# A change to a kernel

A Trainium2 kernel in Tile. Each change is traced through the code before it is run; then its result is given, and at the end why.

## The inputs

From the reference program:

~~~python
D_MODEL = 1024
BATCH = 1
SEQ = 1024
DEPTH = 2
CHUNK = 64
N_MIXERS = 2
N_S5_LAYERS = (DEPTH + 1) // 2
N_SGU_LAYERS = DEPTH // 2
BRANCH = D_MODEL
S5_GROUP = 16
S5_GROUPS = BRANCH // S5_GROUP
S5_STATE = 64
SGU_BLOCK = 128
SGU_HEADS = 8
SGU_HEAD_DIM = BRANCH // SGU_HEADS
RMS_EPS = 1e-6
LN_EPS = 1e-5
DT_MIN = 1e-3
DT_MAX = 1e-1
RE_CLIP = -1e-4
kernel_name = "hybrid_s5_gmlp_streaming_trunk"
_first_inputs = setup_inputs
_narrow_inputs = setup_inputs
~~~

The reference program's inputs, by name, type and shape:

~~~text
x: float32 [1, 1024, 1024]
norm_g: float32 [2, 1024]
final_g: float32 [1024]
s5_w_in: float32 [1, 1024, 2048]
s5_A_re: float32 [1, 64, 64]
s5_A_im: float32 [1, 64, 64]
s5_log_dt: float32 [1, 64]
s5_B_re: float32 [1, 64, 64, 16]
s5_B_im: float32 [1, 64, 64, 16]
s5_C_re: float32 [1, 64, 16, 64]
s5_C_im: float32 [1, 64, 16, 64]
s5_D: float32 [1, 1024]
s5_w_glu: float32 [1, 1024, 1024]
s5_b_glu: float32 [1, 1024]
s5_w_out: float32 [1, 1024, 1024]
sgu_w_in: float32 [1, 1024, 3072]
sgu_ln_g: float32 [1, 1024]
sgu_ln_b: float32 [1, 1024]
sgu_w_s: float32 [1, 8, 128, 128]
sgu_b_s: float32 [1, 8, 128]
sgu_w_out: float32 [1, 1024, 1024]
~~~

## The kernel

This version passes the check below.

~~~python
import math
from contextlib import ExitStack
import numpy as np
import concourse.bass as bass
import concourse.tile as tile
from concourse import mybir
from concourse.masks import make_identity
from concourse._compat import with_exitstack
F32 = mybir.dt.float32
F32R = mybir.dt.float32r
I32 = mybir.dt.int32
AF = mybir.ActivationFunctionType
ALU = mybir.AluOpType
PSUM = bass.MemoryType.PSUM
DRAM = bass.MemoryType.DRAM
P = 128
D = 1024
KT = D // P
G = 64
HG = 16
NS = 64
L = 8
NC = D // L
HALF = 512
MAGIC = 12582912.0
FILL = (2, 2, 2, 2, 1)
FILL0 = (1, 1, 1, 1, 1)
WARM = 16
JR = 32
EARLY = 4
RMS_EPS = 1e-6
LN_EPS = 1e-5
RE_CLIP = -1e-4
def split_const(value, bits, parts):
    out = []
    rest = value
    for _ in range(parts - 1):
        e = math.floor(math.log2(abs(rest)))
        q = 2.0 ** (e - bits + 1)
        c = math.floor(rest / q) * q
        out.append(c)
        rest -= c
    out.append(float(np.float32(rest)))
    return out
@with_exitstack
def trunk(ctx, tc, x, norm_g, final_g, s5_w_in, A_re, A_im, log_dt, B_re, B_im, C_re, C_im,
          s5_D, w_glu, b_glu, s5_w_out, sgu_w_in, ln_g, ln_b, w_s, b_s, sgu_w_out, out):
    nc = tc.nc
    in_order = [False]
    class Engine:
        def __init__(self, engine):
            self.engine = engine
        def __getattr__(self, name):
            def issue(*args, **kwargs):
                ins = getattr(self.engine, name)(*args, **kwargs)
                return tc.keep_in_program_order(ins) if in_order[0] else ins
            return issue
    V, S, GP, T, Q = (Engine(e) for e in (nc.vector, nc.scalar, nc.gpsimd, nc.tensor, nc.sync))
    x2 = x[0]
    o2 = out[0]
    const = ctx.enter_context(tc.tile_pool(name="const", bufs=1))
    wsp = ctx.enter_context(tc.tile_pool(name="ws", bufs=2))
    stp = ctx.enter_context(tc.tile_pool(name="st", bufs=2))
    smp = ctx.enter_context(tc.tile_pool(name="small", bufs=2))
    psp = ctx.enter_context(tc.tile_pool(name="ps", bufs=1, space=PSUM))
    drp = ctx.enter_context(tc.tile_pool(name="dr", bufs=1, space=DRAM))
    ident = const.tile([P, P], F32, name="ident")
    make_identity(nc, ident)
    banks, bank_n = {"mm": [0, 1, 2, 3], "aux": [4, 5, 6, 7]}, {}
    def bank(kind):
        n = bank_n[kind] = bank_n.get(kind, -1) + 1
        return psp.tile([P, HALF], F32, name=kind, tag=f"bank{banks[kind][n % len(banks[kind])]}")
    def mmps():
        return bank("mm")
    def auxps():
        return bank("aux")
    rawp = []
    raw_n = [0]
    def raw_tile(shape):
        raw_n[0] += 1
        return rawp[raw_n[0] % len(rawp)].tile(shape, F32, name="raw", tag="raw")
    def mm3(ps, a, b, first, last):
        (ah, al), (bh, bl) = a, b
        T.matmul(ps, lhsT=ah, rhs=bh, start=first, stop=False)
        T.matmul(ps, lhsT=ah, rhs=bl, start=False, stop=False)
        T.matmul(ps, lhsT=al, rhs=bh, start=False, stop=last)
    def sub_hi(eng, lo, src, hi):
        eng.tensor_tensor(lo, src, hi.bitcast(F32), ALU.subtract)
    def rsqrt(v, w=1, between=lambda: None):
        y, t, q = (smp.tile([P, w], F32, name=f"rs_{c}{w}") for c in "ytq")
        def square_by_v():
            if w == 1:
                V.scalar_tensor_tensor(t, y, y[:, 0:1], v, ALU.mult, ALU.mult)
            else:
                V.tensor_tensor(t, y, y, ALU.mult)
                between()
                V.tensor_tensor(t, t, v, ALU.mult)
            between()
        V.tensor_scalar(y.bitcast(I32), v.bitcast(I32), -0.5, 1597463007.0, ALU.mult, ALU.add)
        between()
        square_by_v()
        V.scalar_tensor_tensor(y, t, -3.0, y, ALU.add, ALU.mult)
        between()
        square_by_v()
        V.tensor_scalar(q, t, -0.01171875, 0.15625, ALU.mult, ALU.add)
        between()
        V.tensor_tensor(q, q, t, ALU.mult)
        between()
        V.scalar_tensor_tensor(y, q, -0.9375, y, ALU.add, ALU.mult)
        return y
    def load_w(src, col0, lo_eng=None, raw=None):
        if raw is None:
            raw = raw_tile([P, KT, P])
        Q.dma_start(raw, src[:, col0:col0 + P].rearrange("(k p) c -> p k c", p=P))
        hi = wsp.tile([P, KT, P], F32R, name="w_hi", tag="hi")
        lo = wsp.tile([P, KT, P], F32R, name="w_lo", tag="lo")
        S.activation(hi, raw, AF.Copy)
        sub_hi(lo_eng or V, lo, raw, hi)
        return hi, lo
    def project(ps, w, a, half):
        hi, lo = w
        mh, ml = a
        cs = slice(half * HALF, (half + 1) * HALF)
        for k in range(KT):
            mm3(ps, (hi[:, k], lo[:, k]), (mh(k)[:, cs], ml(k)[:, cs]), k == 0, k == KT - 1)
    def load_panel(src, col0, hi, lo, c0, lo_eng=None):
        for kc in range(KT // 2):
            raw = raw_tile([P, 2, HALF])
            Q.dma_start(raw, src[2 * kc * P:2 * (kc + 1) * P, col0:col0 + HALF].rearrange("(k p) c -> p k c", p=P))
            for i in range(2):
                h = hi(2 * kc + i)[:, c0:c0 + HALF]
                S.activation(h, raw[:, i], AF.Copy)
                sub_hi(lo_eng or V, lo(2 * kc + i)[:, c0:c0 + HALF], raw[:, i], h)
    def apply_panel(ps, a, n, hi, lo, c0):
        ahi, alo = a
        ns = slice(n * P, (n + 1) * P)
        for k in range(KT):
            mm3(ps, (ahi(k, ns), alo(k, ns)), (hi(k)[:, c0:c0 + HALF], lo(k)[:, c0:c0 + HALF]), k == 0, k == KT - 1)
    def cmul(eng, orr, oi, ar, ai, br, bi, t):
        eng.tensor_tensor(orr, ar, br, ALU.mult)
        eng.tensor_tensor(t, ai, bi, ALU.mult)
        eng.tensor_tensor(orr, orr, t, ALU.subtract)
        eng.tensor_tensor(oi, ar, bi, ALU.mult)
        eng.tensor_tensor(t, ai, br, ALU.mult)
        eng.tensor_tensor(oi, oi, t, ALU.add)
    A = ctx.enter_context(tc.tile_pool(name="A", bufs=1))
    ahi = A.tile([P, KT, D], F32R, name="ahi")
    alo = A.tile([P, KT, D], F32R, name="alo")
    def a_hi(k):
        return ahi[:, k]
    def a_lo(k):
        return alo[:, k]
    a_ops = (a_hi, a_lo)
    g0 = const.tile([P, KT], F32, name="g0")
    bglu = const.tile([P, KT], F32, name="bglu")
    rb = const.tile([P, D], F32, name="rb")
    rawp.append(ctx.enter_context(tc.tile_pool(name="raw1", bufs=1, side="right")))
    held_cm = tc.tile_pool(name="held", bufs=1)
    held = held_cm.__enter__()
    per_cm = tc.tile_pool(name="per", bufs=1, side="right")
    per = per_cm.__enter__()
    tmp_cm = tc.tile_pool(name="ptmp", bufs=1, side="right")
    ptmp = tmp_cm.__enter__()
    xp_cm = tc.tile_pool(name="xp", bufs=1, side="right")
    xp = xp_cm.__enter__()
    n_tmp = [0]
    def tmp(shape=(P, G), dt=F32):
        n_tmp[0] += 1
        return ptmp.tile(list(shape), dt, name=f"t{n_tmp[0]}")
    z_d = [drp.tile([P, D], F32, name=f"z_d{i}") for i in range(8)]
    x1_d = [drp.tile([P, D], F32, name=f"x1_d{i}") for i in range(8)]
    u_d = [drp.tile([8, HG, L, NC], F32, name=f"u_d{i}") for i in range(8)]
    y_d = [drp.tile([8, L, HG, NC], F32, name=f"y_d{i}") for i in range(8)]
    t_d = [drp.tile([4, HG, L, P], F32, name=f"t_d{i}") for i in range(16)]
    xh = [xp.tile([P, 4, D], F32, name=f"xh{h}") for h in range(2)]
    ones = xp.tile([P, P], F32, name="ones")
    cnat = xp.tile([P, KT, 3, NS], F32, name="cnat")
    junk = xp.tile([P, D], F32, name="junk")
    anat = tmp((G, 4, NS))
    ldt, ar, ai = tmp(), tmp(), tmp()
    bn, bs, ca, cb = (per.tile([P, G, HG], F32, name=c) for c in ("bn", "bs", "ca", "cb"))
    lp = per.tile([P, 2, G, L + 1], F32, name="lp")
    mu = per.tile([P, 2, G, L], F32, name="mu")
    ph = per.tile([P, 2, 64, 17], F32, name="ph")
    dskip = held.tile([P, 16], F32, name="dskip")
    kpad = [held.tile([P, (2 * L - 1) * HG], F32, name=f"kpad{i}") for i in range(2)]
    eyej = held.tile([P, HG], F32, name="eyej")
    ea = held.tile([P, 2, G], F32, name="ea")
    br, bi = (held.tile([P, G], F32, name=c) for c in ("br", "bi"))
    b0p = [held.tile([P, 8, JR], F32, name=f"b0_{i}") for i in range(2)]
    b0t = held.tile([P, 8, HG], F32, name="b0t")
    def load_x(half, b0, b1, c0, c1):
        Q.dma_start(xh[half][:, b0:b1, c0:c1],
                    x2[half * HALF + b0 * P:half * HALF + b1 * P, c0:c1].rearrange("(b p) c -> p b c", p=P))
    def load_b():
        Q.dma_start(bn[0:NS], B_re[0].rearrange("g p h -> p g h"))
        Q.dma_start(bn[NS:P], B_im[0].rearrange("g p h -> p g h"))
    def load_c():
        for i, src in enumerate((C_re, C_im, C_re)):
            Q.dma_start(cnat[:, :, i], src[0].rearrange("g h p -> (g h) p").rearrange("(t r) p -> r t p", r=P))
        Q.dma_start(bs[0:NS], bn[NS:P])
        Q.dma_start(bs[NS:P], bn[0:NS])
    def load_small():
        for i in range(4):
            Q.dma_start(dskip[i * JR:i * JR + HG], s5_D[0].rearrange("(u g j) -> g j u", g=4, j=HG)[i])
        Q.dma_start(bglu, b_glu[0].rearrange("(k p) -> p k", p=P))
    x_ps = {}
    def x_turn(half, k):
        ps = x_ps[half, k] = auxps()
        for b in range(4):
            T.transpose(ps[:, b * P:(b + 1) * P], xh[half][:, b, k * P:(k + 1) * P], ident)
    def x_hi(half, k):
        S.activation(ahi[:, k, half * HALF:(half + 1) * HALF], x_ps[half, k], AF.Copy, scale=g0[:, k:k + 1])
    def x_lo(half, k):
        hs = slice(half * HALF, (half + 1) * HALF)
        V.scalar_tensor_tensor(alo[:, k, hs], x_ps[half, k], g0[:, k:k + 1], ahi[:, k, hs].bitcast(F32),
                               ALU.mult, ALU.subtract)
    ss, xv = xp.tile([P, KT], F32, name="ss"), xp.tile([P, KT], F32, name="v")
    def x_square(n):
        S.activation(junk, xh[n // 4][:, n % 4], AF.Square, accum_out=ss[:, n:n + 1])
    def x_scale(half, r):
        drs = [xp.tile([P, P], F32, name="dr", tag=f"dr{b}") for b in range(4)]
        for b in range(4):
            S.activation(drs[b], ident, AF.Copy, scale=r[:, b:b + 1])
        return drs
    def x_factor(half, drs):
        ps = auxps()
        for b in range(4):
            T.matmul(ps[:, b * P:(b + 1) * P], lhsT=ones, rhs=drs[b], start=True, stop=True)
        S.activation(rb[:, half * HALF:(half + 1) * HALF], ps, AF.Copy)
    def x_var(half):
        hs = slice(half * 4, half * 4 + 4)
        ts(xv[:, hs], ss[:, hs], 1.0 / D, RMS_EPS, ALU.mult, ALU.add)
        return xv[:, hs]
    in_w, in_st, in_ps, in_raw = {}, {}, {}, {}
    def w_load(i, raw=None):
        src, col = (s5_w_in[0], i * P) if i < 16 else (w_glu[0], 0)
        in_raw[i] = raw_tile([P, KT, P]) if raw is None else raw
        Q.dma_start(in_raw[i], src[:, col:col + P].rearrange("(k p) c -> p k c", p=P))
    def w_split(i, eng):
        hi = wsp.tile([P, KT, P], F32R, name="w_hi", tag="hi")
        lo = wsp.tile([P, KT, P], F32R, name="w_lo", tag="lo")
        S.activation(hi, in_raw[i], AF.Copy)
        sub_hi(eng, lo, in_raw[i], hi)
        in_w[i] = hi, lo
    def in_mm(i, half, ks, between=lambda: None):
        if ks[0] == 0:
            in_ps[i, half] = mmps()
        hi, lo = in_w[i]
        cs = slice(half * HALF, (half + 1) * HALF)
        ps = in_ps[i, half]
        for k in ks:
            T.matmul(ps, lhsT=hi[:, k], rhs=ahi[:, k, cs], start=k == 0, stop=False)
            T.matmul(ps, lhsT=hi[:, k], rhs=alo[:, k, cs], start=False, stop=False)
        between()
        for k in ks:
            T.matmul(ps, lhsT=lo[:, k], rhs=ahi[:, k, cs], start=False, stop=k == KT - 1)
    def in_out(i, half):
        if half == 0:
            in_st[i] = stp.tile([P, D], F32, name="stage", tag="st")
        st, ps = in_st[i], in_ps[i, half]
        hs = slice(half * HALF, (half + 1) * HALF)
        if i < 8:
            V.tensor_tensor(st.rearrange("p (m c) -> p m c", m=L)[:, ::-1, half * 64:(half + 1) * 64],
                            ps.rearrange("p (c m) -> p m c", m=L), rb[:, hs].rearrange("p (c m) -> p m c", m=L), ALU.mult)
        else:
            V.tensor_tensor(st[:, hs], ps, rb[:, hs], ALU.mult)
    def in_store(i):
        if i < 8:
            Q.dma_start(u_d[i].rearrange("g j m c -> (g j) (m c)"), in_st[i])
        else:
            Q.dma_start(z_d[i - 8], in_st[i])
    ts, stt, tt = V.tensor_scalar, V.scalar_tensor_tensor, V.tensor_tensor
    sg, sgn = tmp((P, 1)), tmp((P, 1))
    dt = tmp()
    sh2 = (P, 2 * G)
    cth, sth = tmp(sh2), tmp(sh2)
    def both(*chains):
        chains = list(chains)
        while chains:
            for c in list(chains):
                try:
                    next(c)
                    yield
                except StopIteration:
                    chains.remove(c)
    def exp(out_, x_, shape):
        xc, n, r, q = tmp(shape), tmp(shape), tmp(shape), tmp(shape)
        ki = tmp(shape, I32)
        l2 = split_const(math.log(2.0), 12, 2)
        yield ts(xc, x_, -100.0, 88.0, ALU.max, ALU.min)
        yield ts(n, xc, 1.0 / math.log(2.0), MAGIC, ALU.mult, ALU.add)
        yield ts(n, n, MAGIC, None, ALU.subtract)
        yield stt(r, n, -l2[0], xc, ALU.mult, ALU.add)
        yield stt(r, n, -l2[1], r, ALU.mult, ALU.add)
        yield ts(q, r, 1.9875691500e-4, None, ALU.mult)
        for i, c in enumerate((1.3981999507e-3, 8.3334519073e-3, 4.1665795894e-2, 1.6666665459e-1, 5.0000001201e-1, 1.0)):
            yield stt(q, q, c, r, ALU.add, ALU.mult)
            if i == 1:
                yield ts(n, n, 127.0, 0.0, ALU.add, ALU.max)
            if i == 2:
                yield ts(ki, n, 254.0, 8388608.0, ALU.min, ALU.mult)
        yield stt(out_, q, 1.0, ki.bitcast(F32), ALU.add, ALU.mult)
    def decay():
        aa = tmp((P, 2, G))
        yield tt(aa[:, 0], ar, dt, ALU.mult)
        yield ts(aa[:, 1], aa[:, 0], float(L), None, ALU.mult)
        yield from exp(ea, aa, (P, 2, G))
    def angles():
        th, n, nh, nl, r, m, q, cn, sn, r2, sv, cv = (tmp(sh2) for _ in range(12))
        yield tt(th[:, 0:G], ai, dt, ALU.mult)
        tv = th[:, 0:G].rearrange("p (b u g) -> p b u g", u=2, g=4)
        for i, f in ((0, float(L)), (1, float(16 * L))):
            for u in range(2):
                us_ = slice(u * NS, (u + 1) * NS)
                yield ts(th[us_, G + 32 * i:G + 32 * (i + 1)].rearrange("p (b g) -> p b g", g=4), tv[us_, :, u], f, None,
                         ALU.mult)
        yield ts(n, th, 2.0 / math.pi, MAGIC, ALU.mult, ALU.add)
        yield ts(n, n, MAGIC, None, ALU.subtract)
        yield ts(nh, n, 1.0 / 2048.0, MAGIC, ALU.mult, ALU.add)
        yield ts(nh, nh, MAGIC, 2048.0, ALU.subtract, ALU.mult)
        yield tt(nl, n, nh, ALU.subtract)
        def rest():
            src = th
            for c in split_const(math.pi / 2.0, 12, 3):
                yield stt(r, nh, -c, src, ALU.mult, ALU.add)
                yield stt(r, nl, -c, r, ALU.mult, ALU.add)
                src = r
            yield tt(r2, r, r, ALU.mult)
        def quadrant():
            yield ts(q, n, 0.25, -0.375, ALU.mult, ALU.add)
            yield ts(q, q, MAGIC, None, ALU.add)
            yield ts(q, q, MAGIC, None, ALU.subtract)
            yield stt(m, q, -4.0, n, ALU.mult, ALU.add)
            yield ts(cn, m, 2.0, None, ALU.subtract)
            yield ts(sn, m, 1.0, None, ALU.subtract)
            yield stt(cn, cn, -1.0, cn, ALU.mult, ALU.max)
            yield stt(sn, sn, -1.0, sn, ALU.mult, ALU.max)
            yield ts(cn, cn, 1.0, None, ALU.subtract)
            yield ts(sn, sn, -1.0, 1.0, ALU.mult, ALU.add)
        def sine():
            yield ts(sv, r2, -1.9515295891e-4, None, ALU.mult)
            for c in (8.3321608736e-3, -1.6666654611e-1):
                yield stt(sv, sv, c, r2, ALU.add, ALU.mult)
            yield stt(sv, sv, 1.0, r, ALU.add, ALU.mult)
        def cosine():
            yield ts(cv, r2, 2.443315711809948e-5, None, ALU.mult)
            for c in (-1.388731625493765e-3, 4.166664568298827e-2, -0.5):
                yield stt(cv, cv, c, r2, ALU.add, ALU.mult)
            yield ts(cv, cv, 1.0, None, ALU.add)
        yield from both(rest(), quadrant())
        yield from both(sine(), cosine())
        yield tt(cth, cn, cv, ALU.mult)
        yield tt(nh, sn, sv, ALU.mult)
        yield tt(sth, sn, cv, ALU.mult)
        yield tt(nl, cn, sv, ALU.mult)
        yield tt(cth, cth, nh, ALU.subtract)
        yield tt(sth, sth, nl, ALU.add)
    def vmul(orr, oi, ar_, ai_, br_, bi_, t, t2):
        yield tt(orr, ar_, br_, ALU.mult)
        yield tt(t, ai_, bi_, ALU.mult)
        yield tt(oi, ar_, bi_, ALU.mult)
        yield tt(t2, ai_, br_, ALU.mult)
        yield tt(orr, orr, t, ALU.subtract)
        yield tt(oi, oi, t2, ALU.add)
    def powers():
        l1r, l1i = lp[:, 0, :, 1], lp[:, 1, :, 1]
        tb, tc_ = tmp((P, G, L)), tmp((P, G, L))
        yield tt(l1r, ea[:, 0], cth[:, 0:G], ALU.mult)
        yield tt(l1i, ea[:, 0], sth[:, 0:G], ALU.mult)
        def beta():
            den, nr, t1, t2 = tmp(), tmp(), tmp(), tmp()
            yield tt(den, ar, ar, ALU.mult)
            yield tt(t1, ai, ai, ALU.mult)
            yield ts(nr, l1r, 1.0, None, ALU.subtract)
            yield tt(den, den, t1, ALU.add)
            yield tt(br, nr, ar, ALU.mult)
            yield V.reciprocal(den, den)
            yield tt(t2, l1i, ai, ALU.mult)
            yield tt(bi, l1i, ar, ALU.mult)
            yield tt(t1, nr, ai, ALU.mult)
            yield tt(br, br, t2, ALU.add)
            yield tt(bi, bi, t1, ALU.subtract)
            yield tt(br, br, den, ALU.mult)
            yield GP.tensor_tensor(bi, bi, den, ALU.mult)
        def lam():
            for k in (1, 2, 4):
                sh = [P, G, k]
                yield from vmul(lp[:, 0, :, k + 1:2 * k + 1], lp[:, 1, :, k + 1:2 * k + 1],
                                lp[:, 0, :, 1:k + 1], lp[:, 1, :, 1:k + 1],
                                lp[:, 0, :, k:k + 1].broadcast_to(sh), lp[:, 1, :, k:k + 1].broadcast_to(sh),
                                tb[:, :, 0:k], tc_[:, :, 0:k])
        yield from both(beta(), lam())
        sh = [P, G, L]
        yield from vmul(mu[:, 0], mu[:, 1], lp[:, 0, :, 1:], lp[:, 1, :, 1:], br.unsqueeze(2).broadcast_to(sh),
                        bi.unsqueeze(2).broadcast_to(sh), tb, tc_)
    def phases():
        te = xp.tile([P, 64, 8], F32, name="te")
        for i, a in ((0, cth), (1, sth)):
            GP.tensor_copy(ph[:, i, :, 1:2], a[:, G:2 * G].unsqueeze(2))
        for k, n in ((1, 64), (2, 64), (4, 64), (8, 32)):
            cmul(GP, ph[:, 0, 0:n, k + 1:2 * k + 1], ph[:, 1, 0:n, k + 1:2 * k + 1],
                 ph[:, 0, 0:n, 1:k + 1], ph[:, 1, 0:n, 1:k + 1],
                 ph[:, 0, 0:n, k:k + 1].broadcast_to([P, n, k]), ph[:, 1, 0:n, k:k + 1].broadcast_to([P, n, k]),
                 te[:, 0:n, 0:k])
    def make_b0(b):
        gs = slice(b * 8, (b + 1) * 8)
        shb = [P, 8, HG]
        bv = b0p[b % 2][:, :, 0:HG]
        GP.tensor_tensor(bv, br[:, gs].unsqueeze(2).broadcast_to(shb), bn[:, gs], ALU.mult)
        GP.tensor_tensor(b0t, bi[:, gs].unsqueeze(2).broadcast_to(shb), bs[:, gs], ALU.mult)
        GP.tensor_tensor(bv, bv, b0t, ALU.add)
    def c_turn(q):
        for dst, off in ((ca, 0), (cb, NS)):
            ps = auxps()
            for i in range(4):
                T.transpose(ps[:, i * P:(i + 1) * P],
                            cnat[:, q * 4 + i].rearrange("p a b -> p (a b)")[:, off:off + P], ident)
            dv = dst[:, q * 32:(q + 1) * 32].rearrange("p g h -> p (g h)")
            if off == 0:
                S.activation(dv, ps, AF.Copy, scale=sg[:, 0:1])
            else:
                S.activation(dv, ps, AF.Copy, scale=-1.0)
    UG = 4
    U4 = [P, UG, NC]
    NB = {"wn": 2, "xn": 5, "wt": 3, "e": 2, "cs": 3, "ysb": 1, "hh": 2, "traw": 3, "us": 4}
    tabs, wns, wts, xns, css, tts, us, hhs, gqs, rots, s1s, ggs, out_ps = ({} for _ in range(13))
    pool = {}
    def unit_tile(shape, name):
        return pool["wk"].tile(shape, F32, name=name, bufs=NB.get(name, 2))
    def tab_ops(b):
        e = pool["gen"].tile([P, 2, UG, 8, 16], F32, name="e", bufs=NB["e"])
        t = pool["gen"].tile([P, UG, 8, 16], F32, name="et")
        sh = [P, UG, 8, 16]
        b_r, b_i = (ph[:, i, b * UG:(b + 1) * UG, 0:16].unsqueeze(2).broadcast_to(sh) for i in range(2))
        a_r, a_i = (ph[:, i, 32 + b * UG:32 + (b + 1) * UG, 0:8].unsqueeze(3).broadcast_to(sh) for i in range(2))
        tabs[b] = e.rearrange("p r g a b -> p r g (a b)")
        yield GP.tensor_tensor(e[:, 0], a_r, b_r, ALU.mult)
        yield GP.tensor_tensor(t, a_i, b_i, ALU.mult)
        yield GP.tensor_tensor(e[:, 0], e[:, 0], t, ALU.subtract)
        yield GP.tensor_tensor(e[:, 1], a_r, b_i, ALU.mult)
        yield GP.tensor_tensor(t, a_i, b_r, ALU.mult)
        yield GP.tensor_tensor(e[:, 1], e[:, 1], t, ALU.add)
    def put_powers(b):
        gs = slice(b * 8, (b + 1) * 8)
        gqs[b] = bank("gq")[:, 0:4 * 64].rearrange("p (i r g l) -> p i r g l", i=2, r=2, g=8)
        S.activation(gqs[b][:, 0], lp[:, :, gs, 0:L], AF.Copy)
        S.activation(gqs[b][:, 1], mu[:, :, gs], AF.Copy)
    def gen_ops(u):
        gs = slice(u * UG, (u + 1) * UG)
        os_ = slice((u % 2) * UG, (u % 2) * UG + UG)
        lq, mq = ([gqs[u // 2][:, i, r, os_] for r in range(2)] for i in range(2))
        def outer(dst, ch, pw, first, second):
            sh = list(dst.shape)
            tv = bank("tv").rearrange("p (g a b) -> p g a b", g=UG, a=sh[2])
            pr, pi = (a.unsqueeze(5 - ch).broadcast_to(sh) for a in pw)
            c1, c2 = (a.unsqueeze(ch).broadcast_to(sh) for a in (first, second))
            yield V.tensor_tensor(dst, pr, c1, ALU.mult)
            yield V.tensor_tensor(tv, pi, c2, ALU.mult)
            yield V.tensor_tensor(dst, tv, dst, ALU.add)
        wns[u] = pool["gen"].tile([P, UG, HG, L], F32, name="wn", bufs=NB["wn"])
        yield from outer(wns[u], 3, mq, bn[:, gs], bs[:, gs])
        xns[u] = unit_tile([P, UG, L, HG], "xn")
        yield from outer(xns[u], 2, lq, ca[:, gs], cb[:, gs])
    def w_turn(u):
        ps = wts[u] = auxps()
        for i in range(UG):
            T.transpose(ps[:, i * P:(i + 1) * P], wns[u][:, i].rearrange("p j m -> p (j m)"), ident)
    def w_copy(u):
        wt = unit_tile([P, UG, P], "wt")
        S.activation(wt.rearrange("p g c -> p (g c)"), wts[u], AF.Copy)
        wts[u] = wt
    k_ps = {}
    def k_mm(u):
        o = (u % 2) * UG
        ps = k_ps[u] = auxps()
        for i in range(UG):
            T.matmul(ps[i * JR:(i + 1) * JR, 0:P], lhsT=b0p[u // 2 % 2][:, o + i],
                     rhs=xns[u][:, i].rearrange("p d h -> p (d h)"), start=True, stop=True)
    def k_copy(u):
        S.activation(kpad[u % 2][:, L * HG:], k_ps[u][:, HG:P], AF.Copy)
    def k_skip(u):
        V.scalar_tensor_tensor(kpad[u % 2][:, (L - 1) * HG:L * HG], eyej, dskip[:, u:u + 1], k_ps[u][:, 0:HG],
                               ALU.mult, ALU.add)
    def k_store(u):
        for i in range(UG):
            k_ = kpad[u % 2][i * JR:i * JR + HG]
            Q.dma_start(t_d[u][i], bass.AP(k_.tensor, k_.offset, [k_.ap[0], (HG, L), (1, P)]))
    def load_toep(u):
        tts[u] = unit_tile([P, UG, P], "traw")
        Q.dma_start(tts[u], t_d[u].rearrange("g j m x -> (j m) g x"))
    def load_cs(u):
        r0 = (u % 2) * NS
        css[u] = unit_tile([P, 2, UG, NC], "cs")
        for r in range(2):
            Q.dma_start(css[u][r * NS:(r + 1) * NS], tabs[u // 2][r0:r0 + NS])
    def load_u(u):
        b, o = u // 2, (u % 2) * UG
        us[u] = unit_tile(U4, "us")
        Q.dma_start(us[u], u_d[b][o:o + UG].rearrange("g j m c -> (j m) g c"))
    def in_turn(u):
        ps = bank("rot")
        rots[u] = ps.rearrange("p (g c) -> p g c", g=UG)
        for i in range(UG):
            T.matmul(ps[:, i * P:(i + 1) * P], lhsT=wts[u][:, i], rhs=us[u][:, i], start=True, stop=True)
    def swap_in(u):
        s1 = s1s[u] = unit_tile(U4, "s1")
        S.activation(s1[0:NS], rots[u][NS:P], AF.Copy)
        S.activation(s1[NS:P], rots[u][0:NS], AF.Copy, scale=-1.0)
    def rot_si(u):
        GP.tensor_tensor(s1s[u], s1s[u], css[u][:, 1], ALU.mult)
    def rot_co(u):
        V.tensor_tensor(rots[u], rots[u], css[u][:, 0], ALU.mult)
    def rot_add(u):
        V.tensor_tensor(rots[u], rots[u], s1s[u], ALU.add)
    def scan(u):
        ggs[u] = unit_tile(U4, "gg")
        for i in range(UG):
            g = u * UG + i
            V.tensor_tensor_scan(ggs[u][:, i], ea[:, 1, g:g + 1].to_broadcast([P, NC]), rots[u][:, i], 0.0,
                                 ALU.mult, ALU.add)
    def swap_out(u):
        S.activation(rots[u][0:NS], ggs[u][NS:P], AF.Copy, scale=-1.0)
        S.activation(rots[u][NS:P], ggs[u][0:NS], AF.Copy)
    def back_co(u):
        hhs[u] = unit_tile(U4, "hh")
        GP.tensor_tensor(hhs[u], ggs[u], css[u][:, 0], ALU.mult)
    def back_si(u):
        V.tensor_tensor(rots[u], rots[u], css[u][:, 1], ALU.mult)
    def back_add(u):
        V.tensor_tensor(hhs[u], rots[u], hhs[u], ALU.add)
    def out_mm(u, i):
        if i == 0:
            out_ps[u] = auxps()
        ps = out_ps[u]
        T.matmul(ps[:, i * P:(i + 1) * P], lhsT=tts[u][:, i], rhs=us[u][:, i], start=True, stop=False)
        T.matmul(ps[:, i * P + 1:(i + 1) * P], lhsT=xns[u][:, i].rearrange("p l h -> p (l h)"),
                 rhs=hhs[u][:, i, 0:NC - 1], start=False, stop=True)
    def out_copy(u):
        b, o = u // 2, (u % 2) * UG
        ysb = unit_tile(U4, "ysb")
        S.activation(ysb.rearrange("p g c -> p (g c)"), out_ps[u], AF.Gelu_apprx_tanh)
        S.dma_start(y_d[b][o:o + UG].rearrange("g l h c -> (l h) g c"), ysb)
    b_pool, bh, bl = [], {}, {}
    c_n = [0]
    def ctile(dt=F32, shape=(P, D)):
        c_n[0] += 1
        return b_pool[1].tile(list(shape), dt, name="c", tag=f"c{c_n[0] % 8}")
    def btile(k, kind, dt=F32R, shape=(P, D)):
        return b_pool[0 if kind == "lo" or k < EARLY else 1].tile(list(shape), dt, name=f"{kind}{k}", tag=f"{kind}{k}")
    def b_hi(k):
        return bh[k]
    def b_lo(k):
        return bl[k]
    def by_l(a):
        return a.rearrange("p (l c) -> p l c", l=L // 2)
    def of_frames(a, half):
        return a.rearrange("p (c l) -> p l c", l=L)[:, half * (L // 2):(half + 1) * (L // 2)]
    def load_y(k):
        bl[k] = btile(k, "lo")
        yt = bl[k].bitcast(F32)
        for g in range(8):
            (S if k == KT - 1 and g % 2 else Q).dma_start(yt[g * HG:(g + 1) * HG].rearrange("p (l c) -> p l c", l=L),
                                                          y_d[k][g].rearrange("l h c -> h l c"))
    def y_split(k):
        bh[k] = btile(k, "hi")
        for half in range(2):
            hs = slice(half * HALF, (half + 1) * HALF)
            S.activation(bh[k][:, hs], bl[k][:, hs].bitcast(F32), AF.Copy)
            sub_hi(V, bl[k][:, hs], bl[k][:, hs].bitcast(F32), bh[k][:, hs])
    in_order[0] = True
    warm = smp.tile([P, 1], F32, name="warm")
    GP.memset(warm, 0.0)
    GP.memset(ones, 1.0)
    GP.memset(dskip, 0.0)
    S.dma_start(ldt, log_dt[0].partition_broadcast(P))
    S.dma_start(anat[:, 0], A_re[0])
    S.dma_start(anat[:, 2], A_im[0])
    S.activation(warm, warm, AF.Square)
    raw_x = xp.tile([P, KT, P], F32, name="raw_x")
    Q.dma_start(g0, norm_g[0].rearrange("(k p) -> p k", p=P))
    for b in range(4):
        load_x(0, b, b + 1, 0, HALF)
    w_load(0)
    load_x(0, 0, 2, HALF, D)
    load_x(0, 2, 4, HALF, D)
    w_load(1, raw_x)
    for c in range(2):
        for b in (0, 2):
            load_x(1, b, b + 2, c * HALF, (c + 1) * HALF)
    GP.memset(ph[:, 0, :, 0:1], 1.0)
    GP.memset(ph[:, 1, :, 0:1], 0.0)
    GP.memset(lp[:, 0, :, 0], 1.0)
    GP.memset(lp[:, 1, :, 0], 0.0)
    for kp in kpad:
        GP.memset(kp[:, 0:(L - 1) * HG], 0.0)
    for b0 in b0p:
        GP.memset(b0[:, :, HG:JR], 0.0)
    GP.memset(sg[0:NS], 1.0)
    GP.memset(sg[NS:P], -1.0)
    GP.memset(sgn[0:NS], -1.0)
    GP.memset(sgn[NS:P], 1.0)
    tt(eyej, ident[:, 0:HG], ident[:, JR:JR + HG], ALU.add)
    for i in range(2, P // JR):
        tt(eyej, eyej, ident[:, i * JR:i * JR + HG], ALU.add)
    GP.tensor_copy(anat[:, 1], anat[:, 0])
    GP.tensor_copy(anat[:, 3], anat[:, 2])
    ps_a = auxps()
    for _ in range(WARM):
        T.transpose(ps_a[:, HALF - P:HALF], ident, ident)
    for i in range(2):
        T.transpose(ps_a[:, i * G:(i + 1) * G], anat[:, 2 * i:2 * i + 2].rearrange("p a b -> p (a b)"), ident[0:G, 0:G])
    for _ in exp(dt, ldt, (P, G)):
        pass
    steps = both(decay(), angles())
    def pull(n=1):
        for _ in range(n):
            next(steps, None)
    ts(ar, ps_a[:, 0:G], RE_CLIP, None, ALU.min)
    V.tensor_copy(ai, ps_a[:, G:2 * G])
    pull(10)
    def x_turns(half, ks):
        for k in ks:
            x_turn(half, k)
    for k in range(4):
        x_turn(0, k)
        x_hi(0, k)
        if k == 2:
            pull(4)
        x_lo(0, k)
        if k == 1:
            w_split(0, GP)
    pull(13)
    in_mm(0, 0, range(0, 4), lambda: x_turns(0, range(4, 8)))
    for k in range(4, 8):
        x_hi(0, k)
        x_lo(0, k)
    in_mm(0, 0, range(4, 8))
    w_load(2)
    load_b()
    w_split(1, V)
    for n in range(4):
        x_square(n)
    pull(15)
    in_mm(1, 0, range(6))
    w_load(3, raw_x)
    load_c()
    r = rsqrt(x_var(0), 4, pull)
    pull(4)
    dr0 = x_scale(0, r)
    x_turns(1, range(3))
    in_mm(1, 0, range(6, 8))
    for k in range(8):
        x_hi(1, k)
        x_lo(1, k)
        if k == 0:
            x_factor(0, dr0)
        if k + 3 < 8:
            x_turn(1, k + 3)
        in_mm(0, 1, [k])
    in_out(0, 0)
    in_out(1, 0)
    for n in range(4, 8):
        x_square(n)
        if n == 5:
            pull(99)
            steps = powers()
            w_split(2, V)
    w_load(4)
    load_small()
    in_mm(1, 1, range(KT))
    pull(4)
    r = rsqrt(x_var(1), 4, pull)
    dr1 = x_scale(1, r)
    S.activation(bs, bs, AF.Copy, scale=sgn[:, 0:1])
    pull(8)
    x_factor(1, dr1)
    in_mm(2, 0, range(KT))
    w_split(3, V)
    in_out(0, 1)
    in_store(0)
    in_out(1, 1)
    in_store(1)
    c_turn(0)
    in_mm(2, 1, range(KT))
    pull(12)
    in_out(2, 0)
    pull(99)
    make_b0(0)
    phases()
    c_turn(1)
    in_mm(3, 0, range(KT))
    xp_cm.__exit__(None, None, None)
    tmp_cm.__exit__(None, None, None)
    wk_cm = tc.tile_pool(name="wk", bufs=1, reuse_waits="tile")
    pool["wk"] = wk_cm.__enter__()
    gen_cm = tc.tile_pool(name="gen", bufs=1, side="right", reuse_waits="tile")
    pool["gen"] = gen_cm.__enter__()
    banks.update(mm=[0, 1], aux=[2, 3], rot=[4, 5], gq=[6], tv=[7])
    todo = [(i, half, k) for i in range(3, 16) for half in range(2) for k in range(KT)
            if (i, half) != (3, 0)]
    outs, splits, loads, stores = [(2, 1), (3, 0)], [4], [], []
    def mm(n):
        while n and todo:
            i, half, k = todo.pop(0)
            in_mm(i, half, [k])
            n -= 1
            if k == KT - 1:
                outs.append((i, half))
                if half == 1:
                    splits.append(i + 2)
    def evict():
        if outs:
            i, half = outs.pop(0)
            in_out(i, half)
            if half == 1:
                stores.append(i)
    def split(eng=GP):
        if splits:
            i = splits.pop(0)
            if i <= 16:
                w_split(i, eng)
                if i < 16:
                    loads.append(i + 1)
    def queue():
        if loads:
            w_load(loads.pop(0))
        if stores:
            in_store(stores.pop(0))
    tab = []
    def pull_tab(n):
        for _ in range(n):
            while tab and next(tab[0], None) is None:
                tab.pop(0)
    def period(p):
        here, last, next_, far = 0 <= p < 16, 0 <= p - 1 < 16, 0 <= p + 2 < 16, 0 <= p + 3 < 16
        gen = gen_ops(p + 3) if far else iter(())
        n = FILL if p >= 0 else FILL0
        if p % 2 == 1 and 2 <= p + 3 < 16:
            tab.append(tab_ops((p + 3) // 2))
        if here:
            in_turn(p)
        next(gen, None)
        if next_:
            load_u(p + 2)
        if p == 0:
            for _ in gen:
                pass
        if here:
            swap_in(p)
            rot_co(p)
            rot_si(p)
        next(gen, None)
        mm(n[0])
        if 0 <= p + 1 < 16:
            load_toep(p + 1)
        next(gen, None)
        if here:
            rot_add(p)
            scan(p)
        if next_:
            w_turn(p + 2)
        mm(n[1])
        if next_:
            w_copy(p + 2)
            k_mm(p + 2)
        pull_tab(1)
        evict()
        if here:
            back_co(p)
            swap_out(p)
        if next_:
            k_copy(p + 2)
            k_skip(p + 2)
            k_store(p + 2)
        mm(n[2])
        pull_tab(2)
        if here:
            back_si(p)
            back_add(p)
        if last:
            for i in range(UG):
                out_mm(p - 1, i)
        mm(n[3])
        split(GP if p >= 0 else V)
        for u in {-2: [], -1: [0, 1]}.get(p, [p + 2]):
            if 0 <= u < 16:
                load_cs(u)
        next(gen, None)
        next(gen, None)
        next(gen, None)
        mm(n[4])
        if last:
            out_copy(p - 1)
        evict()
        queue()
        if p % 2 == 0 and 2 <= p + 4 < 16:
            put_powers((p + 4) // 2)
            make_b0((p + 4) // 2)
    put_powers(0)
    for _ in tab_ops(0):
        pass
    for p in range(-3, 14):
        period(p)
    gen_cm.__exit__(None, None, None)
    per_cm.__exit__(None, None, None)
    b_pool.append(ctx.enter_context(tc.tile_pool(name="B0", bufs=1, side="right", reuse_waits="tile")))
    for p, ks in ((14, (0,)), (15, (1, 2, 3))):
        for k in ks:
            load_y(k)
        period(p)
    for k in range(4, 7):
        load_y(k)
    for i in range(UG):
        out_mm(15, i)
    out_copy(15)
    load_y(7)
    wk_cm.__exit__(None, None, None)
    held_cm.__exit__(None, None, None)
    b_pool.append(ctx.enter_context(tc.tile_pool(name="B1", bufs=1, side="right", reuse_waits="tile")))
    late = ctx.enter_context(tc.tile_pool(name="late", bufs=1, side="right", reuse_waits="tile"))
    rawp.append(ctx.enter_context(tc.tile_pool(name="raw2", bufs=1, side="right", reuse_waits="tile")))
    banks.update(mm=[0, 1, 2, 3], aux=[4, 5, 6, 7])
    for k in range(KT):
        mm(5)
        evict()
        y_split(k)
        split(V)
        queue()
    while todo or outs or stores or splits:
        mm(KT)
        evict()
        split(V)
        queue()
    in_order[0] = False
    w_next = in_w[16]
    b_ops = (b_hi, b_lo)
    banks.update(mm=[0, 1, 2, 3], aux=[4, 5, 6, 7])
    for i in range(KT):
        w = w_next
        if i < KT - 1:
            w_next = load_w(w_glu[0], (i + 1) * P)
        sig, zt, yv = ctile(), ctile(), ctile()
        Q.dma_start(zt, z_d[i])
        for half in range(2):
            hs = slice(half * HALF, (half + 1) * HALF)
            zs = of_frames(zt, half)
            V.tensor_tensor(yv[:, hs], bh[i][:, hs].bitcast(F32), bl[i][:, hs].bitcast(F32), ALU.add)
            S.activation(by_l(sig[:, hs]), zs, AF.Sigmoid)
            V.tensor_tensor(by_l(yv[:, hs]), by_l(yv[:, hs]), zs, ALU.mult)
            V.tensor_tensor(yv[:, hs], yv[:, hs], sig[:, hs], ALU.mult)
            ps = mmps()
            project(ps, w, b_ops, half)
            S.activation(sig[:, hs], ps, AF.Sigmoid, bias=bglu[:, i:i + 1])
            V.tensor_tensor(yv[:, hs], yv[:, hs], sig[:, hs], ALU.mult)
            S.activation(of_frames(ahi[:, i], half), by_l(yv[:, hs]), AF.Copy)
            V.tensor_tensor(of_frames(alo[:, i], half), by_l(yv[:, hs]), of_frames(ahi[:, i], half).bitcast(F32), ALU.subtract)
    gb = late.tile([P, D], F32, name="gb", tag="gb")
    Q.dma_start(gb, norm_g[1].partition_broadcast(P))
    def aslice(k, ns):
        return ahi[:, k, ns]
    def alslice(k, ns):
        return alo[:, k, ns]
    x1 = []
    sq = late.tile([P, 2, KT], F32, name="sq")
    ms = late.tile([P, KT], F32, name="ms")
    def first_half():
        V.tensor_scalar(ms, sq[:, 0], 1.0 / D, RMS_EPS, ALU.mult, ALU.add)
    def second_half(n):
        v = smp.tile([P, 1], F32, name="var")
        V.scalar_tensor_tensor(v, sq[:, 1, n:n + 1], 1.0 / D, ms[:, n:n + 1], ALU.mult, ALU.add)
        return v
    for n in range(KT):
        x1.append(ctile())
        Q.dma_start(x1[n], x2[n * P:(n + 1) * P])
    w_u = None
    xrs = {}
    def turn(n):
        for q in range(2):
            ps = auxps()
            for i in range(4):
                T.transpose(ps[:, i * P:(i + 1) * P], xrs[n][:, (q * 4 + i) * P:(q * 4 + i + 1) * P], ident)
            pv = ps.rearrange("p (k c) -> p k c", k=4)
            hv = ahi[:, q * 4:(q + 1) * 4, n * P:(n + 1) * P]
            S.activation(hv, pv, AF.Copy)
            sub_hi(V, alo[:, q * 4:(q + 1) * 4, n * P:(n + 1) * P], pv, hv)
    for half in range(2):
        hs = slice(half * HALF, (half + 1) * HALF)
        if half == 1:
            first_half()
        load_panel(s5_w_out[0], half * HALF, b_hi, b_lo, half * HALF)
        if half == 1:
            w_u = load_w(sgu_w_in[0], 0)
        for n in range(KT):
            ps = mmps()
            apply_panel(ps, (aslice, alslice), n, b_hi, b_lo, half * HALF)
            V.tensor_tensor(x1[n][:, hs], ps, x1[n][:, hs], ALU.add)
            xr = stp.tile([P, D], F32, name="xr", tag="st")
            S.activation(xr[:, hs], x1[n][:, hs], AF.Square, accum_out=sq[:, half, n:n + 1])
            if half == 1:
                Q.dma_start(x1_d[n], x1[n])
                r = rsqrt(second_half(n))
                for q in range(2):
                    qs = slice(q * HALF, (q + 1) * HALF)
                    V.scalar_tensor_tensor(xr[:, qs], x1[n][:, qs], r[:, 0:1], gb[:, qs], ALU.mult, ALU.mult)
                xrs[n] = xr
                if n:
                    turn(n - 1)
    us_ = [btile(h, "hi", F32) for h in range(8)]
    vs = [btile(h, "lo", F32, (P, KT, P)) for h in range(8)]
    ws_l = [w_u, load_w(sgu_w_in[0], P)]
    def u_half(h, half):
        ps = mmps()
        project(ps, ws_l[h], a_ops, half)
        S.activation(us_[h][:, half * HALF:(half + 1) * HALF], ps, AF.Gelu_apprx_tanh)
    u_half(0, 0)
    turn(KT - 1)
    u_half(1, 0)
    u_half(0, 1)
    u_half(1, 1)
    for h in range(2, 8):
        ws_l.append(load_w(sgu_w_in[0], h * P))
        for half in range(2):
            u_half(h, half)
    wtm = late.tile([P, 8, P], F32, name="wtm")
    wsn = stp.tile([P, 8, P], F32, name="wsn", tag="st")
    Q.dma_start(wsn, w_s[0].rearrange("h t s -> t h s"))
    GP.affine_select(wsn, wsn, pattern=[[0, 8], [-1, P]], compare_op=ALU.is_ge, fill=0.0, base=0, channel_multiplier=1)
    for q in range(2):
        ps = auxps()
        for i in range(4):
            T.transpose(ps[:, i * P:(i + 1) * P], wsn[:, q * 4 + i], ident)
        S.activation(wtm[:, q * 4:(q + 1) * 4].rearrange("p h t -> p (h t)"), ps, AF.Copy)
    lng = stp.tile([P, D], F32, name="lng", tag="st")
    lnb = stp.tile([P, D], F32, name="lnb", tag="st")
    Q.dma_start(lng, ln_g[0].partition_broadcast(P))
    Q.dma_start(lnb, ln_b[0].partition_broadcast(P))
    stats = [late.tile([P, 8, 6], F32, name=f"stats{n}") for n in range(8)]
    for half in range(2):
        chunks = []
        for kc in range(4):
            raw = raw_tile([P, 2, HALF])
            Q.dma_start(raw, sgu_w_in[0][2 * kc * P:2 * (kc + 1) * P, D + half * HALF:D + (half + 1) * HALF]
                        .rearrange("(k p) c -> p k c", p=P))
            h_ = ctile(F32R, (P, 2, HALF))
            l_ = ctile(F32R, (P, 2, HALF))
            S.activation(h_, raw, AF.Copy)
            sub_hi(V, l_, raw, h_)
            chunks.append((h_, l_))
        for n in range(KT):
            ns = slice(n * P, (n + 1) * P)
            ps = mmps()
            for k in range(KT):
                h_, l_ = chunks[k // 2]
                mm3(ps, (ahi[:, k, ns], alo[:, k, ns]), (h_[:, k % 2], l_[:, k % 2]), k == 0, k == KT - 1)
            for i in range(4):
                h = half * 4 + i
                S.activation(vs[h][:, n], ps[:, i * P:(i + 1) * P], AF.Gelu_apprx_tanh)
                V.bn_stats(stats[n][:, h], vs[h][:, n])
            if half == 1:
                mv = smp.tile([P, 2], F32, name="mv")
                V.bn_aggr(mv, stats[n])
                v = smp.tile([P, 1], F32, name="var")
                V.tensor_scalar(v, mv[:, 1:2], LN_EPS, None, ALU.add)
                r = rsqrt(v)
                for h in range(8):
                    V.tensor_scalar(vs[h][:, n], vs[h][:, n], mv[:, 0:1], r[:, 0:1], ALU.subtract, ALU.mult)
                    V.tensor_tensor(vs[h][:, n], vs[h][:, n], lng[:, h * P:(h + 1) * P], ALU.mult)
                    GP.tensor_tensor(vs[h][:, n], vs[h][:, n], lnb[:, h * P:(h + 1) * P], ALU.add)
    bsb_ = late.tile([P, D], F32, name="bsb", tag="gb")
    bsb = bsb_.rearrange("p (h t) -> p h t", h=8)
    Q.dma_start(bsb_, b_s[0].rearrange("h t -> (h t)").partition_broadcast(P))
    zh, zl = [], []
    w_next = load_w(sgu_w_in[0], 2 * D)
    for h in range(8):
        w = w_next
        if h < 7:
            w_next = load_w(sgu_w_in[0], 2 * D + (h + 1) * P)
        sg = ctile()
        mx = ctile()
        for half in range(2):
            hs = slice(half * HALF, (half + 1) * HALF)
            ps = mmps()
            project(ps, w, a_ops, half)
            S.activation(sg[:, hs], ps, AF.Silu)
            GP.tensor_tensor(sg[:, hs], sg[:, hs], us_[h][:, hs], ALU.mult)
            ps = auxps()
            for i in range(4):
                T.matmul(ps[:, i * P:(i + 1) * P], lhsT=vs[h][:, half * 4 + i], rhs=wtm[:, h], start=True, stop=True)
            V.tensor_tensor(mx[:, hs].rearrange("p (n t) -> p n t", n=4), ps.rearrange("p (n t) -> p n t", n=4),
                            bsb[:, h].unsqueeze(1).broadcast_to([P, 4, P]), ALU.add)
            V.tensor_tensor(mx[:, hs], mx[:, hs], sg[:, hs], ALU.mult)
        zh.append(btile(h, "hi"))
        zl.append(btile(h, "lo"))
        S.activation(zh[h], mx, AF.Copy)
        sub_hi(V, zl[h], mx, zh[h])
    x1 = []
    for n in range(KT):
        x1.append(ctile())
        Q.dma_start(x1[n], x1_d[n])
    for half in range(2):
        hs = slice(half * HALF, (half + 1) * HALF)
        if half == 1:
            first_half()
        load_panel(sgu_w_out[0], half * HALF, a_hi, a_lo, half * HALF)
        if half == 0:
            gb2 = late.tile([P, D], F32, name="gb2", tag="gb")
            Q.dma_start(gb2, final_g.partition_broadcast(P))
        for n in range(KT):
            ps = mmps()
            apply_panel(ps, (lambda k, ns: zh[k][:, ns], lambda k, ns: zl[k][:, ns]), n, a_hi, a_lo, half * HALF)
            V.tensor_tensor(x1[n][:, hs], ps, x1[n][:, hs], ALU.add)
            xr = stp.tile([P, D], F32, name="xo", tag="st")
            S.activation(xr[:, hs], x1[n][:, hs], AF.Square, accum_out=sq[:, half, n:n + 1])
            if half == 1:
                v = second_half(n)
                GP.tensor_tensor(x1[n][:, hs], x1[n][:, hs], gb2[:, hs], ALU.mult)
                r = rsqrt(v)
                S.activation(xr[:, 0:HALF], x1[n][:, 0:HALF], AF.Copy, scale=r[:, 0:1])
                S.dma_start(o2[n * P:(n + 1) * P, 0:HALF], xr[:, 0:HALF])
                V.tensor_scalar(xr[:, hs], x1[n][:, hs], r[:, 0:1], None, ALU.mult)
                Q.dma_start(o2[n * P:(n + 1) * P, hs], xr[:, hs])
            else:
                GP.tensor_tensor(x1[n][:, hs], x1[n][:, hs], gb2[:, hs], ALU.mult)
_INS = ["x", "norm_g", "final_g", "s5_w_in", "s5_A_re", "s5_A_im", "s5_log_dt", "s5_B_re", "s5_B_im", "s5_C_re",
        "s5_C_im", "s5_D", "s5_w_glu", "s5_b_glu", "s5_w_out", "sgu_w_in", "sgu_ln_g", "sgu_ln_b", "sgu_w_s", "sgu_b_s",
        "sgu_w_out"]
def kernel(**inputs):
    import numpy as _np
    import concourse.bacc as _bacc
    import concourse.tile as _tile
    from concourse import mybir as _mybir
    from concourse.bass_utils import run_bass_kernel_spmd as _run
    nc = _bacc.Bacc("TRN2", target_bir_lowering=False, num_devices=1)
    arrays, args = {}, []
    for name in _INS:
        a = _np.ascontiguousarray(inputs[name])
        arrays[f"in_{name}"] = a
        args.append(nc.dram_tensor(f"in_{name}", a.shape, _mybir.dt.from_np(a.dtype), kind="ExternalInput").ap())
    args.append(nc.dram_tensor("out_0", (1, D, D), F32, kind="ExternalOutput").ap())
    with _tile.TileContext(nc, schedule_with_timeline_sim=True) as tc:
        trunk(tc, *args)
    r = _run(nc, [arrays], core_ids=[0])
    return r.results[0]["out_0"]
~~~

## The check

Each version is built for the chip and then run in the instruction-level simulator with its race detector on. The run must end, and the outputs must be finite and agree with the reference within bounds. A version can fail by a data race, a semaphore race, a deadlock, NaN or inf, wrong values, a read of memory that it has not written, or a refusal by the build. The simulator fills memory that was never written with NaN and refuses most reads of bytes that still belong to an earlier tile. Tile gives a tile its slot at its first write; tiles of one tag take their slots in the order in which the code first writes them, while other ready work may be reordered; a deadlock over slots is found when the kernel is built.

## Change 1, to the kernel above

~~~diff
--- before.py
+++ after.py
@@ -907,7 +907,7 @@
                 if n:
                     turn(n - 1)
     us_ = [btile(h, "hi", F32) for h in range(8)]
-    vs = [btile(h, "lo", F32, (P, KT, P)) for h in range(8)]
+    vs = [btile(n, "lo", F32) for n in range(KT)]
     ws_l = [w_u, load_w(sgu_w_in[0], P)]
     def u_half(h, half):
         ps = mmps()
@@ -931,11 +931,20 @@
         for i in range(4):
             T.transpose(ps[:, i * P:(i + 1) * P], wsn[:, q * 4 + i], ident)
         S.activation(wtm[:, q * 4:(q + 1) * 4].rearrange("p h t -> p (h t)"), ps, AF.Copy)
-    lng = stp.tile([P, D], F32, name="lng", tag="st")
+    lngc = late.tile([P, 8], F32, name="lngc")
+    Q.dma_start(lngc, ln_g[0].rearrange("(h c) -> c h", c=P))
     lnb = stp.tile([P, D], F32, name="lnb", tag="st")
-    Q.dma_start(lng, ln_g[0].partition_broadcast(P))
     Q.dma_start(lnb, ln_b[0].partition_broadcast(P))
-    stats = [late.tile([P, 8, 6], F32, name=f"stats{n}") for n in range(8)]
+    bsb_ = late.tile([P, D], F32, name="bsb", tag="gb")
+    Q.dma_start(bsb_, b_s[0].rearrange("h t -> (h t)").partition_broadcast(P))
+    for q in range(2):
+        ps = auxps()
+        for i in range(4):
+            h = q * 4 + i
+            T.matmul(ps[:, i * P:(i + 1) * P], lhsT=lnb[:, h * P:(h + 1) * P], rhs=wtm[:, h], start=True, stop=True)
+        V.tensor_tensor(bsb_[:, q * HALF:(q + 1) * HALF], ps, bsb_[:, q * HALF:(q + 1) * HALF], ALU.add)
+    bsb = bsb_.rearrange("p (h t) -> p h t", h=8)
+    stats = [late.tile([P, 2, 6], F32, name=f"stats{n}") for n in range(8)]
     for half in range(2):
         chunks = []
         for kc in range(4):
@@ -953,23 +962,16 @@
             for k in range(KT):
                 h_, l_ = chunks[k // 2]
                 mm3(ps, (ahi[:, k, ns], alo[:, k, ns]), (h_[:, k % 2], l_[:, k % 2]), k == 0, k == KT - 1)
-            for i in range(4):
-                h = half * 4 + i
-                S.activation(vs[h][:, n], ps[:, i * P:(i + 1) * P], AF.Gelu_apprx_tanh)
-                V.bn_stats(stats[n][:, h], vs[h][:, n])
+            hs = slice(half * HALF, (half + 1) * HALF)
+            S.activation(vs[n][:, hs], ps, AF.Gelu_apprx_tanh)
+            V.bn_stats(stats[n][:, half], vs[n][:, hs])
             if half == 1:
                 mv = smp.tile([P, 2], F32, name="mv")
                 V.bn_aggr(mv, stats[n])
                 v = smp.tile([P, 1], F32, name="var")
                 V.tensor_scalar(v, mv[:, 1:2], LN_EPS, None, ALU.add)
                 r = rsqrt(v)
-                for h in range(8):
-                    V.tensor_scalar(vs[h][:, n], vs[h][:, n], mv[:, 0:1], r[:, 0:1], ALU.subtract, ALU.mult)
-                    V.tensor_tensor(vs[h][:, n], vs[h][:, n], lng[:, h * P:(h + 1) * P], ALU.mult)
-                    GP.tensor_tensor(vs[h][:, n], vs[h][:, n], lnb[:, h * P:(h + 1) * P], ALU.add)
-    bsb_ = late.tile([P, D], F32, name="bsb", tag="gb")
-    bsb = bsb_.rearrange("p (h t) -> p h t", h=8)
-    Q.dma_start(bsb_, b_s[0].rearrange("h t -> (h t)").partition_broadcast(P))
+                V.tensor_scalar(vs[n], vs[n], mv[:, 0:1], r[:, 0:1], ALU.subtract, ALU.mult)
     zh, zl = [], []
     w_next = load_w(sgu_w_in[0], 2 * D)
     for h in range(8):
@@ -986,9 +988,9 @@
             GP.tensor_tensor(sg[:, hs], sg[:, hs], us_[h][:, hs], ALU.mult)
             ps = auxps()
             for i in range(4):
-                T.matmul(ps[:, i * P:(i + 1) * P], lhsT=vs[h][:, half * 4 + i], rhs=wtm[:, h], start=True, stop=True)
-            V.tensor_tensor(mx[:, hs].rearrange("p (n t) -> p n t", n=4), ps.rearrange("p (n t) -> p n t", n=4),
-                            bsb[:, h].unsqueeze(1).broadcast_to([P, 4, P]), ALU.add)
+                T.matmul(ps[:, i * P:(i + 1) * P], lhsT=vs[half * 4 + i][:, h * P:(h + 1) * P], rhs=wtm[:, h], start=True, stop=True)
+            V.scalar_tensor_tensor(mx[:, hs].rearrange("p (n t) -> p n t", n=4), ps.rearrange("p (n t) -> p n t", n=4),
+                                   lngc[:, h:h + 1], bsb[:, h].unsqueeze(1).broadcast_to([P, 4, P]), ALU.mult, ALU.add)
             V.tensor_tensor(mx[:, hs], mx[:, hs], sg[:, hs], ALU.mult)
         zh.append(btile(h, "hi"))
         zl.append(btile(h, "lo"))
~~~

### Trace

1. The diff, hunk by hunk.
 - `vs = [btile(n, "lo", F32) for n in range(KT)]`: pool `b_pool[0]`, tags `lo0`..`lo7`, shape [P, D] in place of (P, KT, P). The index changes from head to time block.
 - `lngc` [P, 8] in `late`; `lng` removed; `lnb` keeps tag `st`; `bsb_` moves earlier in tag `gb`; eight matmuls of `lnb` by `wtm` go into two `auxps` banks and are added into `bsb_`; `stats` shrinks to [P, 2, 6].
 - Gelu now writes `vs[n][:, hs]` in one activation; `bn_stats` takes 512 columns; the gain and bias ops per head are removed; one `tensor_scalar` normalizes `vs[n]`.
 - The mixing matmul reads `vs[half * 4 + i][:, h * P:(h + 1) * P]`; the evacuation becomes a `scalar_tensor_tensor` with `lngc[:, h:h + 1]`.

2. Tile sizes. Is the new `vs` larger than its slot? P x 1024 fp32 is 4096 bytes per partition, and (P, 8, 128) is also 4096. In `late`, `lngc` adds 32 bytes, while each `stats` tile falls from 8*6*4 = 192 to 2*6*4 = 48 bytes. There is no growth, so space closes.

3. `lngc` and its values. The DMA reads `ln_g[0].rearrange("(h c) -> c h", c=P)`, so `lngc[c, h]` is gain h*128+c. The mixing product has output partition c (a column of lhsT) and free index t, so a per-partition scalar is the gain of that channel. The DMA writes all 8 columns before the first read. The shape of transfer is the same as that of `bglu`, 128 by 8 single elements, legal but slow. Closed.

4. The bias term. `lnb[s, d]` holds ln_b[d] on every partition s. The matmul with `lhsT=lnb[:, h*128:...]` and `rhs=wtm[:, h]` gives, at (c, t), ln_b[h*128+c] times the sum over s of wtm[s, h, t]. Normalized v mixed, times gain, plus that, plus b_s[h, t], equals the old expression because gain and bias do not depend on s. `bsb_` is filled by its DMA before the add on V, and the product for q covers heads 4q..4q+3, matching columns q*512... Values close.

5. Operand rules. The new `scalar_tensor_tensor` reads PSUM once, `lngc` as a [P, 1] pointer and `bsb` from SBUF, and writes SBUF. The Trainium skill's PSUM page allows a VectorE instruction one tensor input from PSUM, which is met here. All operands start at partition 0. Each matmul output is 128 fp32 columns of a 2 KiB bank, with complete one-shot groups, so clearing written-bits of neighbouring columns loses nothing. Closed.

6. Statistics. `bn_stats` for half 0 and half 1 writes `stats[n][:, 0]` and `[:, 1]`, each 6 values; `bn_aggr` reads both with equal counts of 512. Both are written before `half == 1` aggregates. Closed on the printed code.

7. Tag `gb` and tag `st`. `gb` has one buffer; the earlier `gb` tile is last read in the norm of the `s5_w_out` loop, which precedes and does not depend on `bsb_`. `gb2` comes after the `bsb` reads. In `st` (two buffers), `wsn` and `lnb` are followed by the `xo` tiles, and `lnb` is last read by the two q passes. No cycle here.

8. Lifetime of the `lo` slots. Which tile takes `lo0` after `vs[0]`? In the gating loop, `zl.append(btile(h, "lo"))` is unchanged, so `zl[0]` takes tag `lo0` from pool `B0` with `bufs=1`. Its first write is `sub_hi(V, zl[h], mx, zh[h])` at the end of trip h=0. Before the change, `vs[0]` was head 0 and was read only in trip 0, so it was free by then. Now `vs[0]` is time block 0 and is read by `vs[half * 4 + i]` with half=0, i=0 in every trip, through h=7.

9. Can the scheduler let `zl[0]` wait while later trips go on? `in_order[0]` is False in this section, so ready work can pass a blocked instruction, and a single blocked `sub_hi` is not yet a deadlock. The question is what it holds: `sub_hi` for h=0 reads `mx` of h=0, so that `mx` is not released until `zl[0]` is written.

10. The `c` tags: `tag=f"c{c_n[0] % 8}"` in `b_pool[1]`, `bufs=1`. Each trip calls `sg = ctile()` and `mx = ctile()`, two calls, so trip h+4 is eight calls later and gets the same tags.
 - Trip 0: `sg` takes tag a, `mx` takes tag a+1.
 - Trip 3: a+6 and a+7.
 - Trip 4: `sg` takes a, which is free after trip 0's last multiply; `mx` takes a+1, still held by trip 0's `mx`.
 So `mx` of trip 4 cannot be first written until `sub_hi` of trip 0 has run.

11. Could trip 7's matmuls run anyway, freeing `vs[0]`? Their output goes to `auxps()`, four banks 4..7, two per trip. Trip 4 takes two banks and trip 5 two more. Trip 6's first matmul needs the bank of trip 4, half 0. That bank is released by the `scalar_tensor_tensor` into `mx` of trip 4, which has no slot. Trip 7 comes behind trip 6 in the same banks. The bank count therefore gives at most two trips of run-ahead, not three.

12. The cycle in full: `zl[0]` waits for release of `vs[0]`, which needs the matmul of h=7, half 0; that needs an aux bank whose chain leads back to the evacuation of trip 4; that needs `mx` of trip 4; that needs `mx` of trip 0 released; that needs the write of `zl[0]`. Every edge is a data or slot dependency, so no reordering breaks it. The other `zl[1]`..`zl[3]` are blocked likewise by `vs[1]`..`vs[3]`, read up to h=7.

13. The `hi` tags: `zh[h]` replaces `us_[h]`, read only in trip h, so these remain free of the cycle.

14. Weighing. Arithmetic, operand legality, space and initialization close. The slot cycle of steps 8 to 12 holds on every schedule and is met during scheduling at the build, before any value is computed. The forecast is a deadlock over slots.

Verdict before the run: it deadlocks (chance of passing: 3 in 100).

### Result

The version deadlocked.

~~~text
DeadlockException: Deadlock detected!
Tile gb2_6088 (needed by I-6089, InstDMACopy from kernel.py::55) is waiting for a slot of tag 'gb' of pool 'late' (bufs=1); all of that tag's slots are held by bsb_4786.
Tile lo0_5491 (needed by I-5493, InstTensorTensor from kernel.py::55) is waiting for a slot of tag 'lo0' (without tag= or offset=, a tile's tag is its name) of pool 'B0' (bufs=1); all of that tag's slots are held by lo0_4286.
Tile lo1_5571 (needed by I-5573, InstTensorTensor from kernel.py::55) is waiting for a slot of tag 'lo1' (without tag= or offset=, a tile's tag is its name) of pool 'B0' (bufs=1); all of that tag's slots are held by lo1_4287.
Tile lo2_5651 (needed by I-5653, InstTensorTensor from kernel.py::55) is waiting for a slot of tag 'lo2' (without tag= or offset=, a tile's tag is its name) of pool 'B0' (bufs=1); all of that tag's slots are held by lo2_4288.
Tile lo3_5731 (needed by I-5733, InstTensorTensor from kernel.py::55) is waiting for a slot of tag 'lo3' (without tag= or offset=, a tile's tag is its name) of pool 'B0' (bufs=1); all of that tag's slots are held by lo3_4289.
Tile c_6048 (needed by I-6049, InstDMACopy from kernel.py::55) is waiting for a slot of tag 'c1' of pool 'B1' (bufs=1); all of that tag's slots are held by c_5740.
Tile c_5741 (needed by I-5774, InstTensorScalarPtr from kernel.py::55) is waiting for a slot of tag 'c2' of pool 'B1' (bufs=1); all of that tag's slots are held by c_5421.
Tile c_6052 (needed by I-6053, InstDMACopy from kernel.py::55) is waiting for a slot of tag 'c3' of pool 'B1' (bufs=1); all of that tag's slots are held by c_5820.
Tile c_5821 (needed by I-5854, InstTensorScalarPtr from kernel.py::55) is waiting for a slot of tag 'c4' of pool 'B1' (bufs=1); all of that tag's slots are held by c_5501.
Tile aux_5929 (needed by I-5930, InstMatmult from kernel.py::55) is waiting for a slot of tag 'bank7' of pool 'ps' (bufs=1); all of that tag's slots are held by aux_5769.
[cut]
~~~

## Trying a fix

Steps 8 to 12 found this cycle: lo0_5491 (`zl[0]`) waits on lo0_4286 (`vs[0]`), c_5741 (`mx` of trip 4) on c_5421 (`mx` of trip 0), and aux_5929 on aux_5769. The splits must follow the last mixing matmul without pinning `mx`; the list is cut.

~~~diff
--- before.py
+++ after.py
@@ -992,9 +992,10 @@
             V.scalar_tensor_tensor(mx[:, hs].rearrange("p (n t) -> p n t", n=4), ps.rearrange("p (n t) -> p n t", n=4),
                                    lngc[:, h:h + 1], bsb[:, h].unsqueeze(1).broadcast_to([P, 4, P]), ALU.mult, ALU.add)
-            V.tensor_tensor(mx[:, hs], mx[:, hs], sg[:, hs], ALU.mult)
-        zh.append(btile(h, "hi"))
-        zl.append(btile(h, "lo"))
-        S.activation(zh[h], mx, AF.Copy)
-        sub_hi(V, zl[h], mx, zh[h])
+            V.tensor_tensor(us_[h][:, hs], mx[:, hs], sg[:, hs], ALU.mult)
+    for h in range(8):
+        zh.append(btile(h, "lo"))
+        zl.append(btile(h - 1, "hi") if h else wsp.tile([P, D], F32R, name="zl0", tag="lo"))
+        S.activation(zh[h], us_[h], AF.Copy)
+        sub_hi(V, zl[h], us_[h], zh[h])
     x1 = []
     for n in range(KT):
~~~

Each product now stays in `us_[h]`, so `mx` is freed within its trip and all mixing matmuls can finish. Then `zh[h]` takes `lo{h}`, `zl[0]` an idle 4096-byte slot of `wsp`, and `zl[h]` the slot of `us_[h-1]`, whose split is already done. No tag grows. The risks are a second fault that the cut message hides and the untried wide bias and statistics operations; values should remain within bounds. Chance of passing: 87 in 100.

The patched version passed the check.

The run bears out the deferred splits: no slot cycle is left and the values are within bounds, though it was not run on a chip. The cause's "must follow the last mixing matmul" holds only while `zl` or `zh` takes the `lo` slots of block-wise `vs`. The patch cures the fault and keeps every line of change 1; it gives up the overlap of each head's split with later trips. Keeping `vs` by head would also break the cycle, at the cost of the wide writes.

## Why change 1 failed

A slot of a tag with one buffer is released only after the last use of its tile (here each time a read), and a blocked writer keeps every tile it still has to read. The rule comes from the code and the build's message. Before the change, `vs[h]` was last read in trip h, ahead of the first write of `zl[h]`, so the shared `lo` tags were safe and `mx` was freed within its own trip.

On a chip. The build stops while the instructions are being ordered, so no program exists and nothing reaches a chip.

The trace in hindsight. The forecast was right. Steps 8 to 10 and the bank limit of two trips in step 11 decided it.

Step 7 holds: the wait for `gb` in the message follows from `bsb` reads that never finish, not from a separate fault. Step 11 is false where it says "Trip 7 comes behind trip 6 in the same banks". Four banks at two per trip give trip 7 the banks of trip 5, so its wait runs through trip 5's `mx`, trip 1's `mx` and `zl[1]`. `zl[1]` waits for `vs[1]`, which trip 6 reads too, and trip 6 needs the banks of trip 4, so the chain in step 12 does lead back to trip 4, by that longer way. The cycle of `zl[0]` through trip 4 already closes on trip 6's read of `vs[0]`, so the verdict stands.

The result settles the doubt in step 9: running ahead out of order does not free the slots. The deadlock tested none of the values in steps 3 to 6. The patched version keeps `lngc`, the folded bias and the wide statistics, and its pass bears those steps out in the simulator, as a whole and not hunk by hunk.

To carry over. When a change swaps the index that a set of tiles is split by, recheck each tile's last read against the first write of the later tile that takes its slot; then follow which other slots the blocked writer keeps.
